# A change to a kernel

A Trainium2 kernel in Tile. Each change is traced through the code before it is run; then its result is given, and at the end why.

## The inputs

From the reference program:

~~~python
D_MODEL = 1024
BATCH = 1
SEQ = 512
DEPTH = 2
CHUNK = 64
EPS = 1e-6
POOL_WINDOWS = (2, 4, 8, 16)
POOL_GROUP = D_MODEL // 4
POOL_WIDTH = 4 * POOL_GROUP
SGU_LEN = 128
SGU_HEAD_DIM = 128
SGU_WIDTH = D_MODEL
SGU_HEADS = SGU_WIDTH // SGU_HEAD_DIM
GLA_HEADS = 4
GLA_KW = D_MODEL // 2
GLA_VW = D_MODEL
GLA_DK = GLA_KW // GLA_HEADS
GLA_DV = GLA_VW // GLA_HEADS
GLA_RANK = 16
GLA_TAU = 16.0
SB_HEAD_DIM = 128
SB_WIDTH = D_MODEL
SB_HEADS = SB_WIDTH // SB_HEAD_DIM
SB_QBLOCK = 128
EVEN_SIZES = (POOL_WIDTH, SGU_WIDTH, SGU_WIDTH, POOL_WIDTH + SGU_WIDTH)
ODD_SIZES = (GLA_KW, GLA_KW, GLA_VW, GLA_RANK, SB_WIDTH, SB_WIDTH, SB_WIDTH, GLA_VW + SB_WIDTH)
EVEN_IN = sum(EVEN_SIZES)
ODD_IN = sum(ODD_SIZES)
EVEN_MIX = POOL_WIDTH + SGU_WIDTH
ODD_MIX = GLA_VW + SB_WIDTH
N_EVEN = (DEPTH + 1) // 2
N_ODD = DEPTH // 2
kernel_name = "hybrid_pool_sgu_gla_stickbreak_adaln"
_drawn_inputs = setup_inputs
def setup_inputs(seed: int = 0) -> dict:
    key = jax.random.key(seed)
    ks = jax.random.split(key, 20)
    nrm = lambda k, shape, s: jax.random.normal(k, shape, jnp.float32) * s
    return {
        "x": nrm(ks[0], (BATCH, SEQ, D_MODEL), 1.0),
        "c": nrm(ks[1], (BATCH, D_MODEL), 1.0),
        "ada_w": nrm(ks[2], (DEPTH, D_MODEL, 3 * D_MODEL), 0.5 * D_MODEL ** -0.5),
        "ada_b": nrm(ks[3], (DEPTH, 3 * D_MODEL), 0.02),
        "norm_g": 1.0 + nrm(ks[4], (DEPTH, D_MODEL), 0.05),
        "even_in_w": nrm(ks[5], (N_EVEN, D_MODEL, EVEN_IN), D_MODEL ** -0.5),
        "pool_w": nrm(ks[6], (N_EVEN, 4, POOL_GROUP, POOL_GROUP), POOL_GROUP ** -0.5),
        "pool_scale": 1.0 + nrm(ks[7], (N_EVEN, POOL_WIDTH), 0.1),
        "sgu_norm_g": 1.0 + nrm(ks[8], (N_EVEN, SGU_WIDTH), 0.05),
        "sgu_w": nrm(ks[9], (N_EVEN, SGU_HEADS, SGU_LEN, SGU_LEN), SGU_LEN ** -0.5),
        "sgu_b": 1.0 + nrm(ks[10], (N_EVEN, SGU_HEADS, SGU_LEN), 0.1),
        "even_out_w": nrm(ks[11], (N_EVEN, EVEN_MIX, D_MODEL), EVEN_MIX ** -0.5),
        "odd_in_w": nrm(ks[12], (N_ODD, D_MODEL, ODD_IN), D_MODEL ** -0.5),
        "gla_gate_w": nrm(ks[13], (N_ODD, GLA_RANK, GLA_KW), GLA_RANK ** -0.5),
        "gla_gate_b": nrm(ks[14], (N_ODD, GLA_KW), 0.1),
        "gla_norm_g": 1.0 + nrm(ks[15], (N_ODD, GLA_HEADS, GLA_DV), 0.05),
        "odd_out_w": nrm(ks[16], (N_ODD, ODD_MIX, D_MODEL), ODD_MIX ** -0.5),
        "final_g": 1.0 + nrm(ks[17], (D_MODEL,), 0.05),
    }
def setup_inputs(seed=0):
    import zlib
    import numpy as np
    out = dict(_drawn_inputs(seed))
    spreads = {}
    factors = {'pool_scale': 4.38,
     'sgu_norm_g': 8.0,
     'sgu_b': 3.662,
     'gla_gate_b': 8.0,
     'gla_norm_g': 8.0}
    for name, (base, spread) in spreads.items():
        noise = np.random.default_rng([zlib.crc32(name.encode()), seed]).standard_normal(out[name].shape)
        drawn = base * np.exp(spread * noise) if base else spread * noise
        out[name] = __import__('jax').numpy.asarray(drawn.astype(out[name].dtype))
    for name, factor in factors.items():
        out[name] = (out[name] * factor).astype(out[name].dtype)
    return out
~~~

## The kernel

This version passes the check below.

~~~python
from contextlib import ExitStack
import numpy as np
import concourse.bass as bass
import concourse.tile as tile
from concourse import mybir
from concourse._compat import with_exitstack
F32 = mybir.dt.float32
F32R = mybir.dt.float32r
AF = mybir.ActivationFunctionType
ALU = mybir.AluOpType
PSUM = bass.MemoryType.PSUM
D = 1024
S = 512
P = 128
KT = D // P
TB = S // P
EPS = 1e-6
WINDOWS = (2, 4, 8, 16)
GLA_DK = 128
SB_DH = 128
C_NG = (0, 8)
C_AB = (16, 40)
C_PS = 64
C_SG = 72
C_GB = 80
C_GG = 84
N_COLS = 92
Y_ORDER = (tuple(range(8, 16)) + (6, 7, 4, 5, 2, 3, 0, 1), tuple(range(16)))
def pack_inputs(i):
    f = lambda a: np.ascontiguousarray(np.asarray(a))
    col = lambda a: np.asarray(a).reshape(-1, P).T
    def t_tiles(w, c0):
        k = w.shape[0] // (2 * P)
        return w[:, c0:c0 + 512].reshape(k, 2, P, 512).transpose(0, 2, 1, 3).reshape(k, P, 1024)
    def c_tiles(w, c0):
        k = w.shape[0] // (4 * P)
        return w[:, c0:c0 + 256].reshape(k, 4, P, 256).transpose(0, 2, 1, 3).reshape(k, P, 1024)
    ng, ab = np.asarray(i["norm_g"]), np.asarray(i["ada_b"])
    cols = np.concatenate(
        [col(ng[0]), col(ng[1]), col(ab[0]), col(ab[1]), col(i["pool_scale"]), col(i["sgu_norm_g"]),
         col(i["gla_gate_b"]), col(i["gla_norm_g"])], axis=1)
    w0 = np.asarray(i["even_in_w"])[0]
    w1 = np.asarray(i["odd_in_w"])[0]
    o0 = np.asarray(i["even_out_w"])[0].reshape(16, P, D)[list(Y_ORDER[0])].reshape(16 * P, D)
    o1 = np.asarray(i["odd_out_w"])[0].reshape(16, P, D)[list(Y_ORDER[1])].reshape(16 * P, D)
    g0 = 3072
    first = np.concatenate([w0[:, 2048:2560], w0[:, g0 + 1024:g0 + 1280]], axis=1).reshape(KT, P, 768)
    s0 = [t_tiles(w0, 2560)]
    for c in range(4):
        if c:
            s0.append(c_tiles(w0, g0 + 1024 + 256 * c))
        s0.append(c_tiles(w0, 1024 + 256 * c))
    for c in (3, 2, 1, 0):
        s0 += [c_tiles(w0, 256 * c), c_tiles(w0, g0 + 256 * c)]
    g1 = 5136
    s1 = [t_tiles(w1, 1024), t_tiles(w1, 1536)]
    for c in range(2):
        s1 += [c_tiles(w1, 512 + 256 * c), c_tiles(w1, 256 * c)]
    s1 += [t_tiles(w1, 4112), t_tiles(w1, 4624)]
    for c in range(4):
        s1 += [c_tiles(w1, 2064 + 256 * c), c_tiles(w1, 3088 + 256 * c), c_tiles(w1, g1 + 256 * c)]
    s1 += [c_tiles(w1, g1 + 256 * c) for c in range(4, 8)]
    return {
        "x": f(np.asarray(i["x"])[0]),
        "c": f(i["c"]),
        "cols": f(cols),
        "adaT": f(np.asarray(i["ada_w"]).transpose(0, 2, 1).reshape(48, P, D)),
        "wfirst": f(first),
        "w0": f(np.concatenate(s0)),
        "wo0": f(np.concatenate([t_tiles(o0, 0), t_tiles(o0, 512)])),
        "w1": f(np.concatenate(s1)),
        "wo1": f(np.concatenate([t_tiles(o1, 0), t_tiles(o1, 512)])),
        "wglr": f(w1[:, 2048:2064].reshape(KT, P, 16).transpose(1, 0, 2).reshape(P, KT * 16)),
        "poolw": f(np.asarray(i["pool_w"])[0].reshape(4, 2, P, 256).transpose(0, 2, 1, 3).reshape(4, P, 512)),
        "sguw": f(np.asarray(i["sgu_w"])[0].transpose(2, 0, 1).reshape(P, 1024)),
        "sgub": f(np.asarray(i["sgu_b"])[0].reshape(1, 1024)),
        "gatew": f(np.asarray(i["gla_gate_w"])[0]),
        "fg": f(np.asarray(i["final_g"]).reshape(1, D)),
    }
@with_exitstack
def trunk(ctx: ExitStack, tc: tile.TileContext, d, out):
    nc = tc.nc
    V, A, G, T = nc.vector, nc.scalar, nc.gpsimd, nc.tensor
    const = ctx.enter_context(tc.tile_pool(name="const", bufs=1))
    pool = ctx.enter_context(tc.tile_pool(name="work", bufs=1))
    psum = ctx.enter_context(tc.tile_pool(name="psum", bufs=1, space=PSUM))
    uid = [0]
    def nm(s):
        uid[0] += 1
        return f"{s}_{uid[0]}"
    def slot(tag, dt=F32):
        return pool.tile([P, 512], dt, name=nm(tag), tag=tag, bufs=BUFS[tag])
    def big(n):
        return pool.tile([P, D], F32, name=nm(n), tag="big", bufs=BUFS["big"])
    def sm(n="m", w=1):
        return pool.tile([P, w], F32, name=nm(n), tag="sm", bufs=16)
    def bank(tag="mm"):
        return psum.tile([P, 512], F32, name=nm(tag), tag=tag, bufs=MM_BUFS if tag == "mm" else 8 - MM_BUFS)
    ident = const.tile([P, P], F32, name="ident")
    G.memset(ident, 1.0)
    G.affine_select(out=ident, in_=ident, pattern=[[1, P]], compare_op=ALU.is_equal, fill=0.0, base=0,
                    channel_multiplier=-1)
    ones = const.tile([P, P], F32, name="ones")
    G.memset(ones, 1.0)
    tri = const.tile([P, P], F32, name="tri")
    G.affine_select(out=tri, in_=ones, pattern=[[-1, P]], compare_op=ALU.is_ge, fill=0.0, base=-1,
                    channel_multiplier=1)
    ones_r = const.tile([P, P], F32R, name="ones_r")
    tri_r = const.tile([P, P], F32R, name="tri_r")
    eps_c = const.tile([P, 1], F32, name="eps_c")
    G.memset(eps_c, EPS)
    one_c = const.tile([P, 1], F32, name="one_c")
    G.memset(one_c, 1.0)
    mhalf = const.tile([P, 1], F32, name="mhalf")
    G.memset(mhalf, -0.5)
    rcnt = const.tile([P, 16], F32, name="rcnt")
    for t in range(16):
        G.memset(rcnt[:, t:t + 1], float(np.float32(1.0) / np.float32(t + 1)))
    cols = const.tile([P, N_COLS], F32, name="cols")
    sc = big("sc")
    junk = const.tile([P, 512], mybir.dt.bfloat16, name="junk")
    nc.sync.dma_start(out=sc, in_=d["c"].to_broadcast([P, D]))
    x = [const.tile([P, D], F32, name=f"x{t}") for t in range(TB)]
    for t in range(TB):
        nc.sync.dma_start(out=x[t], in_=d["x"][t * P:(t + 1) * P, :])
    nc.sync.dma_start(out=cols, in_=d["cols"])
    A.activation(out=sc, in_=sc, func=AF.Silu)
    h_hi = [const.tile([P, S], F32R, name=f"hhi{k}") for k in range(KT)]
    h_lo = [const.tile([P, S], F32R, name=f"hlo{k}") for k in range(KT)]
    ada = const.tile([P, 48], F32, name="ada")
    gcol = const.tile([P, 16], F32, name="gcol")
    def raw(src, w=1024):
        t = pool.tile([P, 1024], F32, name=nm("raw"), tag="raw", bufs=BUFS["raw"])
        nc.sync.dma_start(out=t[:, :w], in_=src)
        return t
    def ada_block(l, b):
        n = 24 * l + b
        t = raw(d["adaT"][n])
        V.tensor_tensor_reduce(out=t, in0=t, in1=sc, scale=1.0, scalar=cols[:, C_AB[l] + b:C_AB[l] + b + 1],
                               op0=ALU.mult, op1=ALU.add, accum_out=ada[:, n:n + 1])
        if 8 <= b < 16:
            k = b - 8
            V.scalar_tensor_tensor(out=gcol[:, 8 * l + k:8 * l + k + 1], in0=ada[:, n:n + 1], scalar=1.0,
                                   in1=cols[:, C_NG[l] + k:C_NG[l] + k + 1], op0=ALU.add, op1=ALU.mult)
    def split_w(t, w=1024):
        hi = pool.tile([P, 1024], F32R, name=nm("whi"), tag="whi", bufs=BUFS["w"])
        lo = pool.tile([P, 1024], F32R, name=nm("wlo"), tag="wlo", bufs=BUFS["w"])
        A.activation(out=hi[:, :w], in_=t[:, :w], func=AF.Copy)
        V.tensor_tensor(out=lo[:, :w], in0=t[:, :w], in1=hi.bitcast(F32)[:, :w], op=ALU.subtract)
        return hi, lo
    def split_into(hi, lo, src):
        A.activation(out=hi, in_=src, func=AF.Copy)
        V.tensor_tensor(out=lo, in0=src, in1=hi.bitcast(F32), op=ALU.subtract)
    def split_s(src, w=512):
        hi, lo = slot("r", F32R), slot("r", F32R)
        split_into(hi[:, :w], lo[:, :w], src)
        return hi, lo
    def mm3(o, lh, ll, rh, rl, start, stop):
        T.matmul(o, lh, rh, start=start, stop=False)
        T.matmul(o, lh, rl, start=False, stop=False)
        T.matmul(o, ll, rh, start=False, stop=stop)
    fill = []
    def fillers(n):
        for _ in range(min(n, len(fill))):
            fill.pop(0)()
    def stream(src):
        n = [0]
        def nxt():
            n[0] += 1
            return split_w(raw(src[n[0] - 1]))
        return nxt
    def c_unit(nxt, evac):
        ps = [bank(), bank()]
        for kp in range(2):
            hi, lo = nxt()
            for j in range(2):
                for i in range(4):
                    k = 4 * kp + i
                    c = slice(i * 256 + j * P, i * 256 + (j + 1) * P)
                    mm3(ps[j], hi[:, c], lo[:, c], h_hi[k], h_lo[k], k == 0, k == KT - 1)
        for j in range(2):
            evac(j, ps[j])
    def t_unit(tiles, n, left, evac, tbs=range(TB), groups=None):
        ps = {t: bank() for t in tbs}
        held = {}
        for ts, kps in groups or [(tbs, range(n))]:
            for kp in kps:
                if kp not in held:
                    held[kp] = tiles(kp), left(kp)
                (hi, lo), lefts = held[kp]
                for t in ts:
                    for i in range(2):
                        k = 2 * kp + i
                        lh, ll = lefts[i]
                        r = slice((t - tbs[0]) * P, (t - tbs[0] + 1) * P)
                        c = slice(i * 512, (i + 1) * 512)
                        mm3(ps[t], lh[:, r], ll[:, r], hi[:, c], lo[:, c], k == 0, k == 2 * n - 1)
        for t in tbs:
            evac(t, ps[t])
    def h_left(tbs=range(TB)):
        r = slice(tbs[0] * P, (tbs[-1] + 1) * P)
        return lambda kp: [(h_hi[2 * kp + i][:, r], h_lo[2 * kp + i][:, r]) for i in range(2)]
    def y_left(y, tbs):
        r = slice(tbs[0] * P, (tbs[-1] + 1) * P)
        w = len(tbs) * P
        def f(kp):
            if w == 512:
                return [split_s(y[2 * kp + i]) for i in range(2)]
            hi, lo = slot("r", F32R), slot("r", F32R)
            c = [slice(i * w, (i + 1) * w) for i in range(2)]
            for i in range(2):
                split_into(hi[:, c[i]], lo[:, c[i]], y[2 * kp + i][:, r])
            return [(hi[:, c[i]], lo[:, c[i]]) for i in range(2)]
        return f
    def rms_scale(ssq, n, w=1):
        r = sm("rstd", w)
        G.tensor_scalar(out=r, in0=ssq, scalar1=1.0 / n, scalar2=EPS, op0=ALU.mult, op1=ALU.add)
        G.tensor_tensor(out=r, in0=r, in1=mhalf.to_broadcast([P, w]), op=ALU.pow)
        return r
    def normalise(t, ssc):
        n = big("n")
        V.tensor_scalar(out=n, in0=x[t], scalar1=token_rstd(t, ssc), scalar2=None, op0=ALU.mult)
        return n
    def modulate(l, k, tbs, xn):
        w = P * len(tbs)
        r = slice(tbs[0] * P, tbs[0] * P + w)
        ps = bank("aux")
        for i, t in enumerate(tbs):
            T.transpose(ps[:, i * P:(i + 1) * P], xn[t][:, k * P:(k + 1) * P], ident)
        h = slot("silu")
        A.activation(out=h[:, :w], in_=ps[:, :w], func=AF.Identity, scale=gcol[:, 8 * l + k:8 * l + k + 1],
                     bias=ada[:, 24 * l + k:24 * l + k + 1])
        V.tensor_copy(out=h_hi[k][:, r], in_=h[:, :w])
        V.tensor_tensor(out=h_lo[k][:, r], in0=h[:, :w], in1=h_hi[k].bitcast(F32)[:, r], op=ALU.subtract)
    def gate_rows(l):
        g = big("gbc")
        for n in range(2):
            ps = bank("aux")
            for i in range(4):
                c = 24 * l + 16 + 4 * n + i
                t = pool.tile([P, P], F32, name=nm("rep"), tag="diag", bufs=4)
                V.tensor_scalar(out=t, in0=ones, scalar1=ada[:, c:c + 1], scalar2=None, op0=ALU.mult)
                T.transpose(ps[:, i * P:(i + 1) * P], t, ident)
            A.copy(out=g[:, n * 512:(n + 1) * 512], in_=ps)
        return g
    ss = const.tile([P, 32], F32, name="ss")
    def square(src, c):
        A.activation(out=junk, in_=src, func=AF.Square, accum_out=ss[:, c:c + 1])
    def out_proj(wo, y, gbc, ssc, after):
        def evac(n):
            def f(t, ps):
                c = slice(n * 512, (n + 1) * 512)
                u = slot("misc")
                V.tensor_tensor(out=u, in0=ps, in1=gbc[:, c], op=ALU.mult)
                V.tensor_tensor(out=x[t][:, c], in0=x[t][:, c], in1=u, op=ALU.add)
                square(x[t][:, c], ssc + 2 * t + n)
            return f
        t_unit(lambda kp: split_w(raw(wo[kp])), 8, y_left(y, range(TB)), evac(0))
        for tbs in ((0, 1), (2, 3)):
            t_unit(lambda kp: split_w(raw(wo[8 + kp])), 8, y_left(y, tbs), evac(1), tbs)
            after(tbs)
    def token_rstd(t, ssc):
        s = sm("ssum")
        V.tensor_tensor(out=s, in0=ss[:, ssc + 2 * t:ssc + 2 * t + 1], in1=ss[:, ssc + 2 * t + 1:ssc + 2 * t + 2],
                        op=ALU.add)
        return rms_scale(s, D)
    xn = []
    for t in range(TB):
        for n in range(2):
            square(x[t][:, n * 512:(n + 1) * 512], 2 * t + n)
        xn.append(normalise(t, 0))
    def silu_to(dst):
        def f(j, ps):
            dst[j] = slot("silu")
            A.activation(out=dst[j], in_=ps, func=AF.Silu)
        return f
    v_ps = [bank() for _ in range(TB)]
    g_ps = [bank() for _ in range(2)]
    for k in range(KT):
        ada_block(0, 8 + k)
        ada_block(0, k)
        hi, lo = split_w(raw(d["wfirst"][k], 768), 768)
        modulate(0, k, range(TB), xn)
        for t in range(TB):
            r = slice(t * P, (t + 1) * P)
            mm3(v_ps[t], h_hi[k][:, r], h_lo[k][:, r], hi[:, :512], lo[:, :512], k == 0, k == KT - 1)
        for j in range(2):
            c = slice(512 + j * P, 512 + (j + 1) * P)
            mm3(g_ps[j], hi[:, c], lo[:, c], h_hi[k], h_lo[k], k == 0, k == KT - 1)
    V.tensor_copy(out=ones_r, in_=ones)
    V.tensor_copy(out=tri_r, in_=tri)
    v = [big("v") for _ in range(TB)]
    def tok_evac(dst, n, ssc=None):
        c = slice(n * 512, (n + 1) * 512)
        def f(t, ps):
            A.copy(out=dst[t][:, c], in_=ps)
            if ssc is not None:
                square(dst[t][:, c], ssc + 2 * t + n)
        return f
    for t in range(TB):
        tok_evac(v, 0, 8)(t, v_ps[t])
    sg = [None, None]
    for j in range(2):
        silu_to(sg)(j, g_ps[j])
    for b in range(16, 24):
        fill.append(lambda b=b: ada_block(0, b))
    for k in range(KT):
        fill.append(lambda k=k: ada_block(1, 8 + k))
        fill.append(lambda k=k: ada_block(1, k))
    for b in range(16, 24):
        fill.append(lambda b=b: ada_block(1, b))
    sguw, sgub = [slot("kq"), slot("kq")], [slot("kq"), slot("kq")]
    for n in range(2):
        c = slice(n * 512, (n + 1) * 512)
        nc.sync.dma_start(out=sguw[n], in_=d["sguw"][:, c])
        nc.sync.dma_start(out=sgub[n], in_=d["sgub"][:, c].to_broadcast([P, 512]))
        G.affine_select(out=sguw[n], in_=sguw[n], pattern=[[0, 4], [1, P]], compare_op=ALU.is_ge, fill=0.0,
                        base=0, channel_multiplier=-1)
    nxt = stream(d["w0"])
    t_unit(lambda kp: nxt(), 4, h_left(), tok_evac(v, 1, 8))
    for t in range(TB):
        r = token_rstd(t, 8)
        V.tensor_scalar(out=v[t], in0=v[t], scalar1=r, scalar2=None, op0=ALU.mult)
    y = [None] * 16
    for g in range(4):
        if g:
            sg = [None, None]
            c_unit(nxt, silu_to(sg))
            fillers(2)
        zs = [None, None]
        for j in range(2):
            hd = 2 * g + j
            c = slice((hd % 4) * P, (hd % 4 + 1) * P)
            ps = bank("aux")
            for t in range(TB):
                T.matmul(ps[:, t * P:(t + 1) * P], v[t][:, hd * P:(hd + 1) * P], sguw[hd // 4][:, c], start=True,
                         stop=True)
            zs[j] = slot("z")
            V.scalar_tensor_tensor(
                out=zs[j].rearrange("p (t q) -> p t q", t=TB), in0=ps.rearrange("p (t q) -> p t q", t=TB),
                scalar=cols[:, C_SG + hd:C_SG + hd + 1],
                in1=sgub[hd // 4][:, c].unsqueeze(1).to_broadcast([P, TB, P]), op0=ALU.mult, op1=ALU.add)
            G.tensor_tensor(out=zs[j], in0=zs[j], in1=sg[j], op=ALU.mult)
        def u_evac(j, ps):
            t = slot("y")
            V.tensor_tensor(out=t, in0=ps, in1=zs[j], op=ALU.mult)
            y[8 + 2 * g + j] = t
        c_unit(nxt, u_evac)
        fillers(2)
    def pool_prep(g, ps):
        w = WINDOWS[g]
        a = slot("sp")
        A.copy(out=a, in_=ps)
        s, n = a, 1
        while n < w:
            q = slot("z")
            V.tensor_tensor(out=q[:, n:], in0=s[:, n:], in1=s[:, :S - n], op=ALU.add)
            V.tensor_copy(out=q[:, :n], in_=s[:, :n])
            s, n = q, 2 * n
        p = slot("misc")
        V.scalar_tensor_tensor(out=p, in0=s, scalar=1.0 / w, in1=a, op0=ALU.mult, op1=ALU.subtract)
        e = sm("edge", 16)
        V.tensor_tensor(out=e[:, :w - 1], in0=s[:, :w - 1], in1=rcnt[:, :w - 1], op=ALU.mult)
        V.tensor_tensor(out=p[:, :w - 1], in0=e[:, :w - 1], in1=a[:, :w - 1], op=ALU.subtract)
        return split_s(p)
    for g in (3, 2, 1, 0):
        sg, p = [None, None], [None, None]
        def prep(j, ps):
            p[j] = pool_prep(g, ps)
        c_unit(nxt, prep)
        fillers(2)
        c_unit(nxt, silu_to(sg))
        fillers(2)
        pw = slot("kq")
        nc.sync.dma_start(out=pw, in_=d["poolw"][g])
        pwh, pwl = split_s(pw)
        for j in range(2):
            ps = bank("aux")
            for i in range(2):
                c = slice(i * 256 + j * P, i * 256 + (j + 1) * P)
                mm3(ps, pwh[:, c], pwl[:, c], p[i][0], p[i][1], i == 0, i == 1)
            t = slot("y")
            V.scalar_tensor_tensor(out=t, in0=ps, scalar=cols[:, C_PS + 2 * g + j:C_PS + 2 * g + j + 1],
                                   in1=sg[j], op0=ALU.mult, op1=ALU.mult)
            y[2 * g + j] = t
    fillers(len(fill))
    gbc = gate_rows(0)
    def ln1(tbs):
        xn = {t: normalise(t, 16) for t in tbs}
        for k in range(KT):
            modulate(1, k, tbs, xn)
    out_proj(d["wo0"], [y[i] for i in Y_ORDER[0]], gbc, 16, ln1)
    nxt = stream(d["w1"])
    gv = [big("gv") for _ in range(TB)]
    t_unit(lambda kp: nxt(), 4, h_left(), tok_evac(gv, 0), groups=(((0, 1), (0, 1, 2)), ((2, 3), (0, 1, 2)),
                                                                   ((0, 1, 2, 3), (3,))))
    glr_w = pool.tile([P, 1024], F32R, name="glr_w", tag="whi", bufs=BUFS["w"])
    G.memset(glr_w.bitcast(F32), 0.0)
    gl_raw = pool.tile([P, 128], F32, name="gl_raw", tag="diag", bufs=4)
    nc.sync.dma_start(out=gl_raw, in_=d["wglr"])
    gwv = glr_w.rearrange("p (k c) -> p k c", k=KT)
    grv = gl_raw.rearrange("p (k c) -> p k c", k=KT)
    A.activation(out=gwv[:, :, 0:16], in_=grv, func=AF.Copy)
    V.tensor_tensor(out=gwv[:, :, 16:32], in0=grv, in1=gwv[:, :, 0:16].bitcast(F32), op=ALU.subtract)
    gate_w = slot("silu")
    nc.sync.dma_start(out=gate_w[0:16], in_=d["gatew"])
    nc.sync.dma_start(out=gate_w[16:32], in_=d["gatew"])
    ps = bank("aux")
    for k in range(KT):
        T.matmul(ps, gwv[:, k, :], h_hi[k], start=k == 0, stop=False)
        T.matmul(ps, gwv[:, k, :], h_lo[k], start=False, stop=k == KT - 1)
    glr = slot("silu")
    A.copy(out=glr[0:32], in_=ps[0:32])
    def decay(hd):
        ps = bank("aux")
        T.matmul(ps, gate_w[0:32, hd * P:(hd + 1) * P], glr[0:32], start=True, stop=True)
        bias = cols[:, C_GB + hd:C_GB + hd + 1]
        t = slot("misc")
        A.activation(out=t, in_=ps, func=AF.Abs, bias=bias)
        m = slot("misc")
        V.tensor_scalar(out=m, in0=ps, scalar1=bias, scalar2=0.0, op0=ALU.add, op1=ALU.min)
        A.activation(out=t, in_=t, func=AF.Exp, scale=-1.0)
        A.activation(out=t, in_=t, func=AF.Ln, bias=one_c)
        V.tensor_tensor(out=m, in0=m, in1=t, op=ALU.subtract)
        b = slot("misc")
        for n in range(8):
            c = slice(n * 64, (n + 1) * 64)
            V.tensor_tensor_scan(out=b[:, c], data0=ones[:, :64], data1=m[:, c], initial=0.0, op0=ALU.mult,
                                 op1=ALU.add)
        e, ei, kf = slot("z"), slot("z"), slot("sp")
        A.activation(out=e, in_=b, func=AF.Exp, scale=1.0 / 16)
        A.activation(out=ei, in_=b, func=AF.Exp, scale=-1.0 / 16)
        bv = b.rearrange("p (n c) -> p n c", c=64)
        V.tensor_tensor(out=kf.rearrange("p (n c) -> p n c", c=64), in0=bv[:, :, 63:64].to_broadcast([P, 8, 64]),
                        in1=bv, op=ALU.subtract)
        A.activation(out=kf, in_=kf, func=AF.Exp, scale=1.0 / 16)
        return e, ei, kf
    t_unit(lambda kp: nxt(), 4, h_left(), tok_evac(gv, 1))
    pre = tc.keep_in_program_order(A.preload_act_table_set("natural_log_exp_and_others"))
    exps = ExitStack()
    exps.enter_context(tc.issue_after(pre.ins))
    half = lambda t: t.rearrange("p (n b c) -> p n b c", b=2, c=64)
    y = [None] * 16
    for c in range(2):
        dec = [decay(2 * c + j) for j in range(2)]
        k1, k2, k3, qd, qi = ([None, None] for _ in range(5))
        def k_evac(j, ps):
            e, ei, kf = (half(t) for t in dec[j])
            k1[j], k2[j], k3[j] = slot("kq"), slot("kq"), slot("kq")
            a, b, z, q = half(k1[j]), half(k2[j]), half(k3[j]), half(ps)
            V.tensor_tensor(out=a[:, :, 0], in0=q[:, :, 0], in1=ei[:, :, 0], op=ALU.mult)
            V.tensor_tensor(out=a[:, :, 1], in0=q[:, :, 1], in1=kf[:, :, 1], op=ALU.mult)
            V.tensor_tensor(out=b[:, :, 0], in0=q[:, :, 0], in1=kf[:, :, 0], op=ALU.mult)
            V.tensor_tensor(out=b[:, :, 1], in0=q[:, :, 1], in1=ei[:, :, 1], op=ALU.mult)
            V.tensor_tensor(out=z[:, :, 0], in0=b[:, :, 0], in1=e[:, :, 1, 63:64].to_broadcast([P, 4, 64]),
                            op=ALU.mult)
            G.tensor_copy(out=z[:, :, 1], in_=a[:, :, 1])
        c_unit(nxt, k_evac)
        edec = [None, None]
        def q_evac(j, ps):
            e = half(dec[j][0])
            qd[j], qi[j] = slot("r"), slot("r")
            V.scalar_tensor_tensor(out=qd[j], in0=ps, scalar=GLA_DK ** -0.5, in1=dec[j][0], op0=ALU.mult,
                                   op1=ALU.mult)
            a, b = half(qd[j]), half(qi[j])
            G.tensor_copy(out=b[:, :, 0], in_=a[:, :, 0])
            V.tensor_tensor(out=b[:, :, 1], in0=a[:, :, 1], in1=e[:, :, 0, 63:64].to_broadcast([P, 4, 64]),
                            op=ALU.mult)
            edec[j] = sm("edec", 4)
            V.tensor_tensor(out=edec[j], in0=e[:, :, 0, 63], in1=e[:, :, 1, 63], op=ALU.mult)
        c_unit(nxt, q_evac)
        o = [slot("y") for _ in range(4)]
        st = [None, None]
        for p in range(TB):
            r = slice(p * P, (p + 1) * P)
            ps = bank("aux")
            for j in range(2):
                T.matmul(ps[:, j * P:(j + 1) * P], k1[j][:, r], qd[j][:, r], start=True, stop=True)
                T.matmul(ps[:, (2 + j) * P:(3 + j) * P], k2[j][:, r], qd[j][:, r], start=True, stop=True)
            att = pool.tile([P, 2 * P], F32, name=nm("att"), tag="att", bufs=2)
            av = att.rearrange("p (j q) -> p j q", j=2)
            pv = ps.rearrange("p (j q) -> p j q", j=4)
            V.tensor_copy(out=av[:, :, 0:64], in_=pv[:, 0:2, 0:64])
            V.tensor_copy(out=av[:, :, 64:128], in_=pv[:, 2:4, 64:128])
            G.affine_select(out=att, in_=att, pattern=[[0, 2], [1, P]], compare_op=ALU.is_ge, fill=0.0, base=0,
                            channel_multiplier=-1)
            ps = bank("aux")
            for j in range(2):
                for vt in range(2):
                    c0 = j * 256 + vt * P
                    ov = ps[:, (2 * j + vt) * P:(2 * j + vt + 1) * P]
                    T.matmul(ov, gv[p][:, 512 * c + c0:512 * c + c0 + P], att[:, j * P:(j + 1) * P], start=True, stop=p == 0)
                    if p:
                        T.matmul(ov, st[j][:, vt * P:(vt + 1) * P], qi[j][:, r], start=False, stop=True)
            for i in range(4):
                A.copy(out=o[i][:, r], in_=ps[:, i * P:(i + 1) * P])
            if p == TB - 1:
                break
            ps = bank("aux")
            for j in range(2):
                T.transpose(ps[:, j * P:(j + 1) * P], k3[j][:, r], ident)
            kt = pool.tile([P, 2 * P], F32, name=nm("kt"), tag="att", bufs=2)
            V.tensor_copy(out=kt, in_=ps[:, :2 * P])
            ps = bank("aux")
            for j in range(2):
                c0 = j * 256
                T.matmul(ps[:, c0:c0 + 256], kt[:, j * P:(j + 1) * P], gv[p][:, 512 * c + c0:512 * c + c0 + 256], start=True, stop=True)
            for j in range(2):
                new = pool.tile([P, 256], F32, name=nm("st"), tag="st", bufs=4)
                if p:
                    V.scalar_tensor_tensor(out=new, in0=st[j], scalar=edec[j][:, p:p + 1],
                                           in1=ps[:, j * 256:(j + 1) * 256], op0=ALU.mult, op1=ALU.add)
                else:
                    V.tensor_copy(out=new, in_=ps[:, j * 256:(j + 1) * 256])
                st[j] = new
        for j in range(2):
            hd = 2 * c + j
            q0, q1 = slot("misc"), slot("misc")
            A.activation(out=q0, in_=o[2 * j], func=AF.Square)
            A.activation(out=q1, in_=o[2 * j + 1], func=AF.Square)
            V.tensor_tensor(out=q0, in0=q0, in1=q1, op=ALU.add)
            ps = bank("aux")
            T.matmul(ps, ones, q0, start=True, stop=True)
            A.activation(out=q1, in_=ps, func=AF.Ln, scale=1.0 / 256, bias=eps_c)
            A.activation(out=q1, in_=q1, func=AF.Exp, scale=-0.5)
            for vt in range(2):
                i = 2 * hd + vt
                t = o[2 * j + vt]
                V.scalar_tensor_tensor(out=t, in0=t, scalar=cols[:, C_GG + i:C_GG + i + 1], in1=q1, op0=ALU.mult,
                                       op1=ALU.mult)
                y[i] = t
    sv = [big("sv") for _ in range(TB)]
    for n in range(2):
        t_unit(lambda kp: nxt(), 4, h_left(), tok_evac(sv, n))
    PIECES = (((0, 0),), ((0, 1), (384, 3)), ((0, 2),))
    WID = (512, 512, 256)
    def stick(hd, q, k):
        z, sp, sh, sl = [], [], [], []
        for pc, w in zip(PIECES, WID):
            ps = bank("aux")
            for c0, s in pc:
                T.matmul(ps[:, c0:c0 + (TB - s) * P], k[:, s * P:(s + 1) * P], q[:, s * P:], start=True, stop=True)
            zt, spt = slot("z"), slot("sp")
            t = spt
            V.tensor_copy(out=zt[:, :w], in_=ps[:, :w])
            A.activation(out=t[:, :w], in_=ps[:, :w], func=AF.Abs)
            A.activation(out=t[:, :w], in_=t[:, :w], func=AF.Exp, scale=-1.0)
            A.activation(out=t[:, :w], in_=t[:, :w], func=AF.Ln, bias=one_c)
            V.scalar_tensor_tensor(out=spt[:, :w], in0=zt[:, :w], scalar=0.0, in1=t[:, :w], op0=ALU.max, op1=ALU.add)
            V.tensor_tensor(out=zt[:, :w], in0=zt[:, :w], in1=spt[:, :w], op=ALU.subtract)
            for c0, s in pc:
                G.affine_select(out=spt[:, c0:c0 + P], in_=spt[:, c0:c0 + P], pattern=[[1, P]], compare_op=ALU.is_ge,
                                fill=0.0, base=-1, channel_multiplier=-1)
            z.append(zt)
            sp.append(spt)
            if w == 512:
                a, b = split_s(spt)
                sh.append(a)
                sl.append(b)
        s1, s2_ = sp[1], sp[2]
        ra, rb = slot("misc"), slot("misc")
        V.tensor_tensor(out=rb[:, P:2 * P], in0=s1[:, 384:512], in1=s2_[:, P:2 * P], op=ALU.add)
        V.tensor_copy(out=rb[:, 0:P], in_=s2_[:, 0:P])
        V.tensor_copy(out=rb[:, 2 * P:3 * P], in_=s1[:, 384:512])
        V.tensor_tensor(out=ra[:, P:3 * P], in0=rb[:, 0:2 * P], in1=s1[:, P:3 * P], op=ALU.add)
        V.tensor_copy(out=ra[:, 0:P], in_=s1[:, 0:P])
        rah, ral = split_s(ra[:, :384], 384)
        for i, w in enumerate(WID):
            ps = bank("aux")
            if i < 2:
                T.matmul(ps, tri_r, sh[i], start=True, stop=False)
                T.matmul(ps, tri_r, sl[i], start=False, stop=False)
            else:
                T.matmul(ps[:, :w], tri, sp[i][:, :w], start=True, stop=False)
            if i == 0:
                T.matmul(ps[:, P:], ones_r, rah[:, :384], start=False, stop=False)
                T.matmul(ps[:, P:], ones_r, ral[:, :384], start=False, stop=True)
            elif i == 1:
                T.matmul(ps[:, P:3 * P], ones, rb[:, 0:2 * P], start=False, stop=True)
            else:
                T.matmul(ps[:, P:2 * P], ones, rb[:, 2 * P:3 * P], start=False, stop=True)
            zt = z[i]
            V.tensor_tensor(out=zt[:, :w], in0=zt[:, :w], in1=ps[:, :w], op=ALU.subtract)
            A.activation(out=zt[:, :w], in_=zt[:, :w], func=AF.Exp)
            for c1, s in PIECES[i]:
                G.affine_select(out=zt[:, c1:c1 + P], in_=zt[:, c1:c1 + P], pattern=[[1, P]], compare_op=ALU.is_ge,
                                fill=0.0, base=-1, channel_multiplier=-1)
        ps = bank("aux")
        vc = slice(hd * P, (hd + 1) * P)
        order = ((0, z[0][:, 0:512]), (1, z[1][:, 0:384]), (2, z[2][:, 0:256]), (3, z[1][:, 384:512]))
        for s, w in order:
            T.matmul(ps[:, s * P:], sv[s][:, vc], w, start=s == 0, stop=s == 3)
        y[8 + hd] = slot("y")
        return A.copy(out=y[8 + hd], in_=ps)
    def gate_exp(t, ps):
        u = slot("silu")
        A.activation(out=u, in_=ps, func=AF.Abs)
        A.activation(out=u, in_=u, func=AF.Exp, scale=-1.0)
        A.activation(out=u, in_=u, func=AF.Ln, bias=one_c)
        V.scalar_tensor_tensor(out=u, in0=ps, scalar=0.0, in1=u, op0=ALU.min, op1=ALU.subtract)
        V.tensor_tensor(out=t, in0=t, in1=ps, op=ALU.mult)
        A.activation(out=u, in_=u, func=AF.Exp)
        V.tensor_tensor(out=t, in0=t, in1=u, op=ALU.mult)
    for c in range(4):
        q, k = [None, None], [None, None]
        def q_evac(j, ps):
            q[j] = slot("kq")
            A.mul(out=q[j], in_=ps, mul=SB_DH ** -0.5)
        def k_evac(j, ps):
            k[j] = slot("kq")
            A.copy(out=k[j], in_=ps)
        c_unit(nxt, q_evac)
        c_unit(nxt, k_evac)
        for j in range(2):
            last = stick(2 * c + j, q[j], k[j])
        c_unit(nxt, lambda j, ps: gate_exp(y[2 * c + j], ps))
    exps.close()
    def after(f, *a):
        with tc.issue_after(last.ins):
            f(*a)
    for c in range(4, 8):
        sg = [None, None]
        c_unit(nxt, lambda j, ps: after(silu_to(sg), j, ps))
        for j in range(2):
            t = y[2 * c + j]
            G.tensor_tensor(out=t, in0=t, in1=sg[j], op=ALU.mult)
    gbc = gate_rows(1)
    fg = big("fg")
    nc.sync.dma_start(out=fg, in_=d["fg"].to_broadcast([P, D]))
    def final(tbs):
        for t in tbs:
            r = token_rstd(t, 24)
            for n in range(2):
                c = slice(n * 512, (n + 1) * 512)
                V.scalar_tensor_tensor(out=x[t][:, c], in0=x[t][:, c], scalar=r, in1=fg[:, c], op0=ALU.mult,
                                       op1=ALU.mult)
                nc.sync.dma_start(out=out[t * P:(t + 1) * P, c], in_=x[t][:, c])
    out_proj(d["wo1"], [y[i] for i in Y_ORDER[1]], gbc, 24, final)
BUFS = {"big": 5, "y": 16, "kq": 8, "z": 4, "sp": 3, "r": 8, "misc": 3, "silu": 3, "raw": 3, "w": 3}
MM_BUFS = 6
def kernel(**inputs):
    import concourse.bacc as _bacc
    from concourse.bass_utils import run_bass_kernel_spmd as _run
    nc = _bacc.Bacc("TRN2", target_bir_lowering=False, num_devices=1)
    arrays = {f"in_{n}": a for n, a in pack_inputs(inputs).items()}
    aps = {n[3:]: nc.dram_tensor(n, a.shape, mybir.dt.from_np(a.dtype), kind="ExternalInput").ap()
           for n, a in arrays.items()}
    out = nc.dram_tensor("out", (S, D), F32, kind="ExternalOutput").ap()
    with tile.TileContext(nc) as tc:
        trunk(tc, aps, out)
    r = _run(nc, [arrays], core_ids=[0])
    return np.asarray(r.results[0]["out"]).reshape(1, S, D)
~~~

## The check

Each version is built for the chip and then run in the instruction-level simulator with its race detector on. The run must end, and the outputs must be finite and agree with the reference within bounds. A version can fail by a data race, a semaphore race, a deadlock, NaN or inf, wrong values, a read of memory that it has not written, or a refusal by the build. The simulator fills memory that was never written with NaN and refuses most reads of bytes that still belong to an earlier tile. Tile gives a tile its slot at its first write; tiles of one tag take their slots in the order in which the code first writes them, while other ready work may be reordered; a deadlock over slots is found when the kernel is built. The race detector takes semaphore waits and drains, with what follows from them, as order. Queue order serves between TensorE's matmuls and transposes, except in the row-tile case below; on another engine it does not order a compute instruction's write after an earlier compute instruction's read, whatever the distance. It also counts as data races, when nothing orders them, two engines on one PSUM bank and 32-partition quadrant, reads included; two matmuls from different row tiles of one tiling mode into one bank and quadrant; and two Pool instructions in which different Q7 cores both read or both write the same 16 partitions, the cores being counted from each operand's start partition. A wait on an engine's compute instruction covers its earlier compute instructions. Most reads of SBUF or PSUM bytes last written under another tensor's name are refused, padding included.

## Change 1, to the kernel above

~~~diff
--- before.py
+++ after.py
@@ -119,12 +119,18 @@
     cols = const.tile([P, N_COLS], F32, name="cols")
     sc = big("sc")
     junk = const.tile([P, 512], mybir.dt.bfloat16, name="junk")
-    nc.sync.dma_start(out=sc, in_=d["c"].to_broadcast([P, D]))
+    c_row = big("c_row")
+    nc.sync.dma_start(out=c_row[0:1], in_=d["c"])
     x = [const.tile([P, D], F32, name=f"x{t}") for t in range(TB)]
     for t in range(TB):
         nc.sync.dma_start(out=x[t], in_=d["x"][t * P:(t + 1) * P, :])
     nc.sync.dma_start(out=cols, in_=d["cols"])
-    A.activation(out=sc, in_=sc, func=AF.Silu)
+    A.activation(out=c_row[0:1], in_=c_row[0:1], func=AF.Silu)
+    for n in range(2):
+        c = slice(n * 512, (n + 1) * 512)
+        ps = bank("aux")
+        T.matmul(ps, ones[0:1], c_row[0:1, c], start=True, stop=True)
+        V.tensor_copy(out=sc[:, c], in_=ps)
     h_hi = [const.tile([P, S], F32R, name=f"hhi{k}") for k in range(KT)]
     h_lo = [const.tile([P, S], F32R, name=f"hlo{k}") for k in range(KT)]
     ada = const.tile([P, 48], F32, name="ada")
@@ -217,9 +223,9 @@
         G.tensor_scalar(out=r, in0=ssq, scalar1=1.0 / n, scalar2=EPS, op0=ALU.mult, op1=ALU.add)
         G.tensor_tensor(out=r, in0=r, in1=mhalf.to_broadcast([P, w]), op=ALU.pow)
         return r
-    def normalise(t, ssc):
-        n = big("n")
-        V.tensor_scalar(out=n, in0=x[t], scalar1=token_rstd(t, ssc), scalar2=None, op0=ALU.mult)
+    def normalise(t, rstd, n=None):
+        n = n if n is not None else big("n")
+        V.tensor_scalar(out=n, in0=x[t], scalar1=rstd, scalar2=None, op0=ALU.mult)
         return n
     def modulate(l, k, tbs, xn):
         w = P * len(tbs)
@@ -230,7 +236,10 @@
         h = slot("silu")
         A.activation(out=h[:, :w], in_=ps[:, :w], func=AF.Identity, scale=gcol[:, 8 * l + k:8 * l + k + 1],
                      bias=ada[:, 24 * l + k:24 * l + k + 1])
-        V.tensor_copy(out=h_hi[k][:, r], in_=h[:, :w])
+        if l == 0:
+            A.activation(out=h_hi[k][:, r], in_=h[:, :w], func=AF.Copy)
+        else:
+            V.tensor_copy(out=h_hi[k][:, r], in_=h[:, :w])
         V.tensor_tensor(out=h_lo[k][:, r], in0=h[:, :w], in1=h_hi[k].bitcast(F32)[:, r], op=ALU.subtract)
     def gate_rows(l):
         g = big("gbc")
@@ -246,7 +255,7 @@
     ss = const.tile([P, 32], F32, name="ss")
     def square(src, c):
         A.activation(out=junk, in_=src, func=AF.Square, accum_out=ss[:, c:c + 1])
-    def out_proj(wo, y, gbc, ssc, after):
+    def out_proj(wo, y, gbc, ssc, after, mid=lambda: None):
         def evac(n):
             def f(t, ps):
                 c = slice(n * 512, (n + 1) * 512)
@@ -256,8 +265,10 @@
                 square(x[t][:, c], ssc + 2 * t + n)
             return f
         t_unit(lambda kp: split_w(raw(wo[kp])), 8, y_left(y, range(TB)), evac(0))
+        mid()
         for tbs in ((0, 1), (2, 3)):
-            t_unit(lambda kp: split_w(raw(wo[8 + kp])), 8, y_left(y, tbs), evac(1), tbs)
+            t_unit(lambda kp: split_w(raw(wo[8 + kp])), 8, y_left(y, tbs), evac(1), tbs,
+                   ((tbs, range(5)), (tbs[:1], (5, 6, 7)), (tbs[1:], (5, 6, 7))))
             after(tbs)
     def token_rstd(t, ssc):
         s = sm("ssum")
@@ -266,9 +277,13 @@
         return rms_scale(s, D)
     xn = []
     for t in range(TB):
-        for n in range(2):
-            square(x[t][:, n * 512:(n + 1) * 512], 2 * t + n)
-        xn.append(normalise(t, 0))
+        n = big("n")
+        if t % 2 == 0:
+            A.activation(out=n, in_=x[t], func=AF.Square, accum_out=ss[:, t:t + 1])
+        else:
+            V.tensor_tensor_reduce(out=n, in0=x[t], in1=x[t], scale=1.0, scalar=0.0, op0=ALU.mult, op1=ALU.add,
+                                   accum_out=ss[:, t:t + 1])
+        xn.append(normalise(t, rms_scale(ss[:, t:t + 1], D), n))
     def silu_to(dst):
         def f(j, ps):
             dst[j] = slot("silu")
@@ -290,18 +305,23 @@
     V.tensor_copy(out=ones_r, in_=ones)
     V.tensor_copy(out=tri_r, in_=tri)
     v = [big("v") for _ in range(TB)]
-    def tok_evac(dst, n, ssc=None):
+    def tok_evac(dst, n):
         c = slice(n * 512, (n + 1) * 512)
         def f(t, ps):
-            A.copy(out=dst[t][:, c], in_=ps)
-            if ssc is not None:
-                square(dst[t][:, c], ssc + 2 * t + n)
+            if t % 2:
+                V.tensor_copy(out=dst[t][:, c], in_=ps)
+            else:
+                A.copy(out=dst[t][:, c], in_=ps)
         return f
+    def tok_square(dst, n, ssc):
+        for t in range(TB):
+            square(dst[t][:, n * 512:(n + 1) * 512], ssc + 2 * t + n)
     for t in range(TB):
-        tok_evac(v, 0, 8)(t, v_ps[t])
+        tok_evac(v, 0)(t, v_ps[t])
     sg = [None, None]
     for j in range(2):
         silu_to(sg)(j, g_ps[j])
+    tok_square(v, 0, 8)
     for b in range(16, 24):
         fill.append(lambda b=b: ada_block(0, b))
     for k in range(KT):
@@ -317,7 +337,8 @@
         G.affine_select(out=sguw[n], in_=sguw[n], pattern=[[0, 4], [1, P]], compare_op=ALU.is_ge, fill=0.0,
                         base=0, channel_multiplier=-1)
     nxt = stream(d["w0"])
-    t_unit(lambda kp: nxt(), 4, h_left(), tok_evac(v, 1, 8))
+    t_unit(lambda kp: nxt(), 4, h_left(), tok_evac(v, 1))
+    tok_square(v, 1, 8)
     for t in range(TB):
         r = token_rstd(t, 8)
         V.tensor_scalar(out=v[t], in0=v[t], scalar1=r, scalar2=None, op0=ALU.mult)
@@ -363,14 +384,7 @@
         V.tensor_tensor(out=e[:, :w - 1], in0=s[:, :w - 1], in1=rcnt[:, :w - 1], op=ALU.mult)
         V.tensor_tensor(out=p[:, :w - 1], in0=e[:, :w - 1], in1=a[:, :w - 1], op=ALU.subtract)
         return split_s(p)
-    for g in (3, 2, 1, 0):
-        sg, p = [None, None], [None, None]
-        def prep(j, ps):
-            p[j] = pool_prep(g, ps)
-        c_unit(nxt, prep)
-        fillers(2)
-        c_unit(nxt, silu_to(sg))
-        fillers(2)
+    def pool_out(g, p, sg):
         pw = slot("kq")
         nc.sync.dma_start(out=pw, in_=d["poolw"][g])
         pwh, pwl = split_s(pw)
@@ -383,13 +397,29 @@
             V.scalar_tensor_tensor(out=t, in0=ps, scalar=cols[:, C_PS + 2 * g + j:C_PS + 2 * g + j + 1],
                                    in1=sg[j], op0=ALU.mult, op1=ALU.mult)
             y[2 * g + j] = t
+    prev = None
+    for g in (3, 2, 1, 0):
+        sg, p = [None, None], [None, None]
+        def prep(j, ps):
+            p[j] = pool_prep(g, ps)
+        c_unit(nxt, prep)
+        fillers(2)
+        if prev:
+            pool_out(*prev)
+        c_unit(nxt, silu_to(sg))
+        fillers(2)
+        prev = g, p, sg
+    pool_out(*prev)
     fillers(len(fill))
     gbc = gate_rows(0)
     def ln1(tbs):
-        xn = {t: normalise(t, 16) for t in tbs}
+        xn = {t: normalise(t, token_rstd(t, 16)) for t in tbs}
         for k in range(KT):
             modulate(1, k, tbs, xn)
-    out_proj(d["wo0"], [y[i] for i in Y_ORDER[0]], gbc, 16, ln1)
+    pre = []
+    def preload():
+        pre.append(tc.keep_in_program_order(A.preload_act_table_set("natural_log_exp_and_others")))
+    out_proj(d["wo0"], [y[i] for i in Y_ORDER[0]], gbc, 16, ln1, preload)
     nxt = stream(d["w1"])
     gv = [big("gv") for _ in range(TB)]
     t_unit(lambda kp: nxt(), 4, h_left(), tok_evac(gv, 0), groups=(((0, 1), (0, 1, 2)), ((2, 3), (0, 1, 2)),
@@ -436,9 +466,6 @@
         A.activation(out=kf, in_=kf, func=AF.Exp, scale=1.0 / 16)
         return e, ei, kf
     t_unit(lambda kp: nxt(), 4, h_left(), tok_evac(gv, 1))
-    pre = tc.keep_in_program_order(A.preload_act_table_set("natural_log_exp_and_others"))
-    exps = ExitStack()
-    exps.enter_context(tc.issue_after(pre.ins))
     half = lambda t: t.rearrange("p (n b c) -> p n b c", b=2, c=64)
     y = [None] * 16
     for c in range(2):
@@ -614,7 +641,6 @@
         for j in range(2):
             last = stick(2 * c + j, q[j], k[j])
         c_unit(nxt, lambda j, ps: gate_exp(y[2 * c + j], ps))
-    exps.close()
     def after(f, *a):
         with tc.issue_after(last.ins):
             f(*a)
@@ -630,12 +656,16 @@
     def final(tbs):
         for t in tbs:
             r = token_rstd(t, 24)
-            for n in range(2):
+            V.tensor_tensor(out=x[t][:, 512:], in0=x[t][:, 512:], in1=fg[:, 512:], op=ALU.mult)
+            A.mul(out=x[t][:, :512], in_=x[t][:, :512], mul=r)
+            V.tensor_scalar(out=x[t][:, 512:], in0=x[t][:, 512:], scalar1=r, scalar2=None, op0=ALU.mult)
+            for n, e in ((1, nc.sync), (0, nc.scalar)):
                 c = slice(n * 512, (n + 1) * 512)
-                V.scalar_tensor_tensor(out=x[t][:, c], in0=x[t][:, c], scalar=r, in1=fg[:, c], op0=ALU.mult,
-                                       op1=ALU.mult)
-                nc.sync.dma_start(out=out[t * P:(t + 1) * P, c], in_=x[t][:, c])
-    out_proj(d["wo1"], [y[i] for i in Y_ORDER[1]], gbc, 24, final)
+                e.dma_start(out=out[t * P:(t + 1) * P, c], in_=x[t][:, c])
+    def scale_first():
+        for t in range(TB):
+            V.tensor_tensor(out=x[t][:, :512], in0=x[t][:, :512], in1=fg[:, :512], op=ALU.mult)
+    out_proj(d["wo1"], [y[i] for i in Y_ORDER[1]], gbc, 24, final, scale_first)
 BUFS = {"big": 5, "y": 16, "kq": 8, "z": 4, "sp": 3, "r": 8, "misc": 3, "silu": 3, "raw": 3, "w": 3}
 MM_BUFS = 6
 def kernel(**inputs):
~~~

### Trace

1. Hunks in order.
 - Prologue: `c_row` (tag `big`, 1 partition written) takes the DMA and the Silu, then two K=1 matmuls through `aux` banks into `sc`.
 - `normalise` now takes `rstd` and an optional tile.
 - `modulate` at l=0 writes `h_hi` on ScalarE.
 - `out_proj` gains `mid` and a three-part `groups` for its second half.
 - First norm: one full-width square per token block, into `ss` columns 0..3, with a `big` tile as the discarded output.
 - `tok_evac` alternates engines, and `tok_square` is separate.
 - Pool loop: the body tail becomes `pool_out`, called one group late. It touches tags `r`, `kq`, `silu`, `y` and `aux`.
 - The table preload moves into the first `out_proj`; `exps` and its ordering are removed.
 - `final` is split between VectorE and ScalarE, with stores from sync and scalar; `scale_first` multiplies by `fg` early.

2. Prologue operands. `ones[0:1]` is [1,128] and `c_row[0:1, c]` is [1,512], so the output is [128,512] fp32, which is 2 KiB or one bank. Partition 0 of `c_row` is written by the DMA, then by Silu; `ones` is written by `G.memset`. Each output is 1.0 times the Silu of `c`, with no other term. Both halves of `sc` are copied before `ada_block` reads them. Partitions 1..127 of `c_row` are never read, since both matmul operands stop at `[0:1]`.

3. Does tag `big` (5 slots) hold? First writes run c_row, sc, n0, n1, n2, n3. The sixth, n3, needs a slot while `sc` stays live for the fillers. `c_row`'s last readers are the two matmuls, which need only `ones` and an `aux` bank, so n3 gets that slot. The four `v` tiles then follow the four `xn` tiles, whose last reads are the k=7 transposes. `sc` + 4 = 5, so it fits.

4. First norm. For t=0 ScalarE writes `n` and `ss[:, 0:1]`; for t=1 VectorE does the same with `scalar=0.0`, so the sum starts at zero. `rms_scale(ss[:, t:t+1], D)` divides the full 1024-wide sum by 1024, which is right now that there is one column per block. `normalise` then overwrites all of `n`. The second norm writes columns 8..15, the others 16..23 and 24..31, so none collides.

5. `modulate` at l=0: `A.activation(out=h_hi[k][:, r], in_=h[:, :w], func=AF.Copy)` writes F32R exactly as `split_w` does, and the low part is still taken against `h_hi`. The values remain a consistent split.

6. `tok_evac`/`tok_square`: `tok_square(v, 0, 8)` gives columns 8,10,12,14 and `tok_square(v, 1, 8)` gives 9,11,13,15. Both come before `v` is scaled. The callers with `gv` and `sv` pass two arguments, which fits the new signature.

7. Pool loop, tag `r` (`"r": 8`). `split_s` takes two `r` slots. `pool_prep` ends in `return split_s(p)`, so each group's `p` holds 2 × 2 = 4 slots.
 - First trip, g=3: `c_unit(nxt, prep)` first-writes r tiles 1..4. `prev` is None, so no `pool_out` runs. The Silu unit takes no `r`. `prev = 3, p, sg`.
 - Second trip, g=2: `c_unit(nxt, prep)` first-writes r tiles 5..8. Then `pool_out(3, ...)` runs `pwh, pwl = split_s(pw)`, which are r tiles 9 and 10.

8. Can tile 9 get a slot? Are any of tiles 1..4 finished by then? Their only readers are `mm3(ps, pwh[:, c], pwl[:, c], p[i][0], p[i][1], ...)` inside `pool_out(3)`. Those matmuls read `pwh` and `pwl`, which are tiles 9 and 10. Tiles 5..8 are read only in `pool_out(2)`, whose own split comes later still, in the g=1 trip. All eight slots therefore wait on an instruction that needs a ninth.

9. Could reordering rescue it by writing `pwh` before group 2's splits? Tiles of one tag are first written in code order, and the code writes tiles 5..8 inside `c_unit(nxt, prep)` before `pool_out(*prev)`. In the old order `p` and `pwh`/`pwl` of one group made 6 of 8, and the matmuls freed them. Were any `r` tiles older than these? None is needed: 4 + 4 + 2 = 10 against 8 already settles it. The cycle is closed on every schedule.

10. Other tags in that loop. For `silu` (3), `sg` of g=3 holds 2 and its readers in `pool_out(3)` come before the Silu unit of g=2, so that tag would fit. `kq` has 8 slots: four go to `sguw`/`sgub` until the SGU matmuls finish, then one `pw` at a time. These add no fault.

11. `out_proj` groups. With kp 5,6,7 held, `whi` and `wlo` use 3 of 3 and `r` uses 2 per kp = 6 of 8. kp=7's weights take the slot of kp=4, whose matmuls are all in the first group, so no cycle arises. For tbs=(2,3), t=3 gives `(t - tbs[0]) * P` = 128, the right columns. Each bank gets k=0..15 in order, start at 0 and stop at 15.

12. Preload and tail. The layer-1 exponentials depend on `h_hi` written after `mid()`, and the Trainium skill (ScalarE: Activation LUTs) says a compiler pass puts a load before each activation that needs one, so dropping `exps` changes no value. In `scale_first`, `x[:, :512]` is multiplied after `evac(0)` has squared it. `x[:, 512:]` is multiplied in `final` after its square. Each half gets `fg` and `r` once, and `A.mul` takes a [P,1] operand as the engine's scale allows.

13. Weighing. The prologue, norms, evacuation, held groups and tail close. The one fault is the slot cycle on tag `r` in the g=2 trip: `pwh` of group 3 needs a slot that only matmuls reading `pwh` can free. It depends on no timing, and slot deadlocks are found when the kernel is built, ahead of any simulated value or race. The forecast is a deadlock at build.

Verdict before the run: it deadlocks (chance of passing: 2 in 100).

### Result

The version deadlocked.

~~~text
DeadlockException: Deadlock detected!
Tile rep_394_2072 (needed by I-2073, InstTensorScalarPtr from kernel.py::251) is waiting for a slot of tag 'diag' of pool 'work' (bufs=4); all of that tag's slots are held by rep_389_2058, rep_390_2061, rep_391_2064, rep_392_2067.
Tile r_276_1540 (needed by I-1542, InstActivation from kernel.py::158) is waiting for a slot of tag 'r' of pool 'work' (bufs=8); all of that tag's slots are held by r_224_1322, r_225_1323, r_233_1345, r_234_1346, r_263_1507, r_264_1508, r_271_1527, r_272_1528.
Tile silu_291_1626 (needed by I-1627, InstActivation from kernel.py::290) is waiting for a slot of tag 'silu' of pool 'work' (bufs=3); all of that tag's slots are held by silu_245_1418, silu_246_1420, silu_290_1624.
Tile misc_353_1915 (needed by I-1916, InstTensorScalarPtr from kernel.py::382) is waiting for a slot of tag 'misc' of pool 'work' (bufs=3); all of that tag's slots are held by misc_305_1705, misc_312_1722, misc_347_1901.
Tile whi_424_2205 (needed by I-2207, InstActivation from kernel.py::154) is waiting for a slot of tag 'whi' of pool 'work' (bufs=3); all of that tag's slots are held by whi_403_2091, whi_410_2129, whi_417_2167.
Tile raw_444_2317 (needed by I-2318, InstDMACopy from kernel.py::140) is waiting for a slot of tag 'raw' of pool 'work' (bufs=3); all of that tag's slots are held by raw_423_2203, raw_430_2241, raw_437_2279.
If the tiles on a line above must be live at the same time, raise bufs= for their tag or give some of them another tag.
  line 679, in kernel: with tile.TileContext(nc) as tc:
~~~

## Trying a fix

Steps 7 to 9 found this fault. Tile `r_276_1540` is their ninth tile, the high half of group 3's `pw`; the eight named holders, `r_224_1322` to `r_272_1528`, are the `p` splits of groups 3 and 2. Taking both `pw` halves from `kq` cures it.

~~~diff
--- before.py
+++ after.py
@@ -388,5 +388,6 @@
         pw = slot("kq")
         nc.sync.dma_start(out=pw, in_=d["poolw"][g])
-        pwh, pwl = split_s(pw)
+        pwh, pwl = slot("kq", F32R), slot("kq", F32R)
+        split_into(pwh, pwl, pw)
         for j in range(2):
             ps = bank("aux")
~~~

Tag `r` now holds at most 4 + 4 = 8 tiles, and group 3's matmuls free four before group 1 splits. Tag `kq` takes three tiles per `pool_out`, at most 4 + 3 = 7 of 8 even beside `sguw` and `sgub`, and adds no SBUF bytes. The other waits in the message follow from this one. What remains is a second fault that the build stop hid, in the new prologue, the held groups or the tail. Chance of passing: 86 in 100.

The patched version passed the check.

The run confirms that the cycle on `r` is gone and that the other waits came with it; the patched version was not run on a chip. The patch cures the fault and keeps the deferred `pool_out`; it gives up only spare `kq` slots. "at most 4 + 3 = 7 of 8" is false as a ceiling: one call needs three, but the next group's `pw` may take the eighth slot early.

## Why change 1 failed

The deciding rule is stated with the check: tiles of one tag are first written in the order in which the code writes them, so `pwh` of group 3 cannot go ahead of group 2's `p` splits. In the first kernel the same split stood before the next group's `prep`, so a group's matmuls needed only 6 of the 8 slots before they could run and free them.

On a chip. The build stops while the instructions are being ordered, so no program exists and nothing reaches a chip.

The trace in hindsight. The forecast was right, and by the right cause. Steps 7 to 9 decide it.

Step 8 is false in two phrases, "Their only readers are" and, of tiles 5..8, "are read only in `pool_out(2)`": the `hi` tiles are also read by `V.tensor_tensor(out=lo, in0=src, in1=hi.bitcast(F32), op=ALU.subtract)`. Those reads need no ninth slot, so the cycle stands.

Step 10 is loose on `kq`: `sgub` is read by the `V.scalar_tensor_tensor` after the SGU matmuls, and "one `pw` at a time" is no limit, since the load of a later `pw` may go early into a free slot. Neither adds a fault.

Step 10's claim for `silu` concerned that tag without the `r` cycle, and the stalled `silu` tile was a knock-on. The patched version passed with `silu`, the held groups of `out_proj`, the moved preload and the tail unchanged, though no run tested any of them alone.

To carry over. When a change delays a consumer by one loop trip, count the slots of each tag for both trips' live tiles plus those of the consumer's own tiles that must be live beside them. If that exceeds `bufs`, the live tiles can be freed only by the consumer or by work that cannot go ahead of it, and the consumer's own tile is first written after them in code order, the slots cannot free.
